# A change to a kernel

A Trainium2 kernel in Tile. Each change is traced through the code before it is run; then its result is given, and at the end why.

## The inputs

From the reference program:

~~~python
D_MODEL = 1024
BATCH = 1
SEQ = 1024
DEPTH = 2
GRID_W = 64
CTX_LEN = 256
N_ATT_HEADS = 4
ATT_HEAD_DIM = 64
ATT_V_DIM = 2 * ATT_HEAD_DIM
QK_WIDTH = N_ATT_HEADS * 2 * ATT_HEAD_DIM
ATT_WIDTH = N_ATT_HEADS * ATT_V_DIM
CONV_WIDTH = D_MODEL // 4
CONV_WIDTH_K = 3
FOURIER_WIDTH = D_MODEL // 4
FOURIER_GROUPS = 4
FOURIER_GROUP_DIM = FOURIER_WIDTH // FOURIER_GROUPS
MIX_WIDTH = ATT_WIDTH + CONV_WIDTH + FOURIER_WIDTH
IN_WIDTH = 2 * QK_WIDTH + ATT_WIDTH + 3 * CONV_WIDTH + FOURIER_WIDTH
SPLITS = (QK_WIDTH, 2 * QK_WIDTH, 2 * QK_WIDTH + ATT_WIDTH,
          2 * QK_WIDTH + ATT_WIDTH + CONV_WIDTH,
          2 * QK_WIDTH + ATT_WIDTH + 2 * CONV_WIDTH,
          2 * QK_WIDTH + ATT_WIDTH + 3 * CONV_WIDTH)
D_FF = 4 * D_MODEL
Q_BLOCK = 128
ROPE_BASE = 10000.0
LN_EPS = 1e-5
RMS_EPS = 1e-5
DEEPNORM_ALPHA = (2 * DEPTH) ** 0.25
DEEPNORM_BETA = (8 * DEPTH) ** -0.25
kernel_name = "hymba_diffattn_conv_fnet_deepnorm_trunk"
def setup_inputs(seed: int = 0) -> dict:
    key = jax.random.key(seed)
    ks = jax.random.split(key, 20)
    f32 = jnp.float32
    D = D_MODEL
    x = jax.random.normal(ks[0], (BATCH, SEQ, D), f32)
    c = jax.random.normal(ks[1], (BATCH, D), f32)
    ctx = jax.random.normal(ks[2], (BATCH, CTX_LEN, D), f32)
    c_ctx = jax.random.normal(ks[3], (D,), f32)
    w_mod = jax.random.normal(ks[4], (DEPTH, D, 6 * D), f32) * D ** -0.5
    b_mod = jax.random.normal(ks[5], (DEPTH, 6 * D), f32) * 0.02
    col_scale = jnp.ones((IN_WIDTH,), f32).at[2 * QK_WIDTH:2 * QK_WIDTH + ATT_WIDTH].set(DEEPNORM_BETA)
    w_in = jax.random.normal(ks[6], (DEPTH, D, IN_WIDTH), f32) * D ** -0.5 * col_scale
    diff_lambda = jax.random.normal(ks[7], (DEPTH, 4, ATT_HEAD_DIM), f32) * 0.1
    subln_w = 1.0 + 0.02 * jax.random.normal(ks[8], (DEPTH, ATT_V_DIM), f32)
    conv_w = jax.random.normal(ks[9], (DEPTH, CONV_WIDTH_K, CONV_WIDTH), f32) * CONV_WIDTH_K ** -0.5
    conv_b = jax.random.normal(ks[10], (DEPTH, CONV_WIDTH), f32) * 0.02
    w_out = jax.random.normal(ks[11], (DEPTH, MIX_WIDTH, D), f32) * MIX_WIDTH ** -0.5 * DEEPNORM_BETA
    ln1_g = 1.0 + 0.02 * jax.random.normal(ks[12], (DEPTH, D), f32)
    ln1_b = 0.02 * jax.random.normal(ks[13], (DEPTH, D), f32)
    w_up = jax.random.normal(ks[14], (DEPTH, D, D_FF), f32) * D ** -0.5 * DEEPNORM_BETA
    w_down = jax.random.normal(ks[15], (DEPTH, D_FF, D), f32) * D_FF ** -0.5 * DEEPNORM_BETA
    ln2_g = 1.0 + 0.02 * jax.random.normal(ks[16], (DEPTH, D), f32)
    ln2_b = 0.02 * jax.random.normal(ks[17], (DEPTH, D), f32)
    return {"x": x, "c": c, "ctx": ctx, "c_ctx": c_ctx, "w_mod": w_mod, "b_mod": b_mod,
            "w_in": w_in, "diff_lambda": diff_lambda, "subln_w": subln_w, "conv_w": conv_w,
            "conv_b": conv_b, "w_out": w_out, "ln1_g": ln1_g, "ln1_b": ln1_b, "w_up": w_up,
            "w_down": w_down, "ln2_g": ln2_g, "ln2_b": ln2_b}
def setup_inputs(seed=0):
    import zlib
    import numpy as np
    out = dict(_drawn_inputs(seed))
    spreads = {}
    factors = {'b_mod': 2.808, 'diff_lambda': 3.539, 'subln_w': 8.0, 'conv_b': 8.0}
    for name, (base, spread) in spreads.items():
        noise = np.random.default_rng([zlib.crc32(name.encode()), seed]).standard_normal(out[name].shape)
        drawn = base * np.exp(spread * noise) if base else spread * noise
        out[name] = __import__('jax').numpy.asarray(drawn.astype(out[name].dtype))
    for name, factor in factors.items():
        out[name] = (out[name] * factor).astype(out[name].dtype)
    return out
~~~

## The kernel

This version passes the check below. Parts that the changes do not touch are left out, as marked.

~~~python
import math
import numpy as np
import concourse.bacc as bacc
import concourse.bass as bass
import concourse.tile as tile
from concourse import mybir
from concourse.bass_utils import run_bass_kernel_spmd
F32 = mybir.dt.float32
F32R = mybir.dt.float32r
AF = mybir.ActivationFunctionType
ALU = mybir.AluOpType
AX = mybir.AxisListType
PSUM = bass.MemoryType.PSUM
DRAM = bass.MemoryType.DRAM
D = 1024
SEQ = 1024
CTX = 256
TOK = SEQ + CTX
DEPTH = 2
NH = 4
FF = 4096
KT = D // 128
NFF = FF // 128
ALPHA = (2 * DEPTH) ** 0.25
SCALE = 64 ** -0.5
LN_EPS = 1e-5
RMS_EPS = 1e-5
Q0, K0, U0, GB0, GC0, FB0 = 0, 4, 8, 10, 12, 14
REST = [(0, 2), (0, 3), (0, 4), (0, 5), (1, 0), (1, 1), (1, 2), (1, 3), (1, 4), (1, 5)]
NREST0 = 3
# ... lines 31 to 37 stand in the diff
PREK = 5
BGS = 3
FILL = 2
MANA = None
LAG = 3
HLOAD = (4, 1)
VLOAD = (2, 0)
SLICES = (3, 5, 8)
SQ = 'scalar'
def host_layout(a):
    a = {k: np.asarray(v) for k, v in a.items()}
# ... lines 49 to 102 left out
def chunks(n):
    out = []
    c = 0
    while c < n:
        out.append((c, min(512, n - c)))
        c += 512
    return out
class Prog:
    def __init__(self, nc, tc, a, out, pools):
        self.nc, self.tc, self.a, self.out = nc, tc, a, out
        self.cp, self.sp, self.pp, self.dp = pools
        self.n = 0
        self.wsrc, self.wrdy = [], []
        self.WQ = 2
# ... lines 117 to 122 stand in the diff
    def s5(self, dt=F32, shape=(128, 1280)):
        return self.sp.tile(list(shape), dt, tag="s5", bufs=self.N5, name=self.nm("a"))
    def s4(self, dt=F32, shape=(128, 1024)):
        return self.sp.tile(list(shape), dt, tag="s4", bufs=self.N4, name=self.nm("b"))
    def sm(self, shape, dt=F32, bufs=4, tag=None):
        tag = tag or "sm" + "x".join(map(str, shape))
        return self.cp.tile(list(shape), dt, tag=tag, bufs=bufs, name=self.nm("c"))
    def cst(self, shape, dt=F32):
        n = self.nm("k")
        return self.cp.tile(list(shape), dt, tag=n, bufs=1, name=n)
    def p3(self):
        t = self.pp.tile([128, 3, 512], F32, tag="p3", bufs=2, name=self.nm("p"))
        return t.rearrange("p a b -> p (a b)")
    def p1(self):
        return self.pp.tile([128, 512], F32, tag="p1", bufs=2, name=self.nm("q"))
    def dr(self, shape, dt=F32):
        n = self.nm("d")
        return self.dp.tile(list(shape), dt, tag=n, bufs=1, name=n)
    def load(self, dst, src):
        if dst.dtype == F32R:
            dst = dst.bitcast(F32)
        self.last_load = self.nc.sync.dma_start(dst, src).ins
    def store(self, dst, src):
        if src.dtype == F32R:
            src = src.bitcast(F32)
        self.sq.dma_start(dst, src)
    def lo(self, out, x, hi, eng=None):
        (eng or self.nc.vector).tensor_tensor(out, x, hi, op=ALU.subtract)
    def mm3(self, out, lh, ll, rh, rl, start, stop):
        mm = self.nc.tensor.matmul
        mm(out, lh, rh, start=start, stop=False)
        mm(out, lh, rl, start=False, stop=False)
        mm(out, ll, rh, start=False, stop=stop)
    def wq_push(self, src, shape, los=None):
        self.wsrc.append((src, shape, los))
    def wq_fill(self, depth):
        while self.wsrc and len(self.wrdy) < depth:
            src, shape, los = self.wsrc.pop(0)
            self.wrdy.append(self.wblock(src, shape, los=los))
    def wget(self):
        self.wq_fill(1)
        return self.wrdy.pop(0)
    def run_bg(self, n):
        while n > 0 and self.bg:
            try:
                n -= next(self.bg[0])
            except StopIteration:
                self.bg.pop(0)
    def flush_bg(self):
# ... lines 172 to 178 stand in the diff
        self.load(c, self.a["cT"])
        self.one = self.cst([128, 2])
        nc.vector.memset(self.one, 1.0)
        self.mhalf = self.cst([128, 10])
        nc.vector.memset(self.mhalf, -0.5)
        self.sT = self.cst([128, KT, 2])
        nc.scalar.activation(self.sT, c, AF.Exp, scale=-1.0)
        nc.vector.tensor_scalar(self.sT, self.sT, 1.0, None, op0=ALU.add)
        nc.vector.reciprocal(self.sT, self.sT)
        nc.vector.tensor_tensor(self.sT, self.sT, c, op=ALU.mult)
# ... lines 189 to 191 left out
        self.modc = self.cst([128, 2, 6, 2, KT])
        self.bmc = self.cst([128, 2, 6, KT])
        self.fold4 = self.cst([4, 2])
        self.grow = {}
# ... lines 196 to 202 left out
    def lam(self):
        nc = self.nc
        dl = self.s4(F32, [128, 2, 4, 64])
        self.load(dl.rearrange("p a b c -> p (a b c)"), self.a["dl"].to_broadcast([128, 512]))
        pr = self.s4(F32, [128, 2, 2, 64])
        dv = dl.rearrange("p a (b two) c -> p a b two c", two=2)
        nc.vector.tensor_tensor(pr, dv[:, :, :, 0], dv[:, :, :, 1], op=ALU.mult)
        sm = self.cst([128, 2, 2])
        nc.vector.reduce_sum(sm, pr, axis=AX.X)
        ex = self.cst([128, 2, 2])
        nc.scalar.activation(ex, sm, AF.Exp)
        self.nlam = self.cst([128, 2])
        nc.vector.tensor_tensor(self.nlam, ex[:, :, 1], ex[:, :, 0], op=ALU.subtract)
        for l in range(2):
# ... lines 217 to 267 stand in the diff
        B = self.cst([128, 2, KT])
        for v in vecs:
            nc.vector.tensor_tensor(A[:, v], self.lnc[:, lc, which], self.modc[:, l, ch + 1, v], op=ALU.mult)
            nc.vector.tensor_tensor(B[:, v], self.lnc[:, lc, which + 1], self.modc[:, l, ch + 1, v], op=ALU.mult)
            nc.vector.tensor_tensor(B[:, v], B[:, v], self.modc[:, l, ch, v], op=ALU.add)
        return A, B
    def first_xmod(self):
        nc = self.nc
        X, raw, wm, pm, rs = [], {}, {}, {}, {}
        def loads(k):
            if k < KT:
                raw[k] = [self.s4(F32, [128, 4, 256]) for _ in range(2)] + [self.s5()]
# ... lines 280 to 328 left out
        ps = [self.p3(), self.p3()]
        self.wq_push(self.a["wi"][0, FB0], [128, KT, 128])
        self.wq_push(self.a["wi"][0, FB0 + 1], [128, KT, 128])
        W = []
        for i in range(KT + 2):
# ... lines 334 to 336 left out
            if i == 1:
                W = [self.wget(), self.wget()]
# ... lines 339 to 346 left out
    def wblock(self, src, shape, eng=None, los=None):
        raw = self.s4(F32, shape)
        self.load(raw, src)
        hi = self.s4(F32R, shape)
        lo = (los or self.s4)(F32R, shape)
        self.nc.scalar.copy(hi, raw)
        self.lo(lo, raw, hi, eng)
        return hi, lo
    def proj(self, X, n, bg=0):
        wh, wl = self.wget()
        self.wq_fill(self.WQ)
        ps = self.p3()
        for c, w in chunks(n):
            if bg:
                self.run_bg(1)
            for kt in range(KT):
                xh, xl = X[kt]
# ... lines 364 to 371 stand in the diff
                yield True
                continue
            c, w = g
            for i in range(2):
                if ps[i] is None:
                    ps[i] = self.p3()
                for kt in range(KT):
                    xh, xl = X[kt]
                    self.mm3(ps[i][:, c:c + w], ws[i][0][:, kt], ws[i][1][:, kt], xh[:, c:c + w], xl[:, c:c + w],
                             kt == 0, kt == KT - 1)
                    if kt % per == per - 1:
                        yield False
        self.ready = ps
# ... lines 385 to 396 left out
        hi = self.s5(F32R)
        lo = self.s5(F32R)
# ... lines 399 to 405 left out
    def vproj(self, X, l, pair):
# ... lines 407 to 409 left out
        for t in range(TOK // 128):
            ps = self.p1()
            sl = slice(128 * t, 128 * t + 128)
# ... lines 413 to 429 left out
        hi = self.s5(F32R)
        lo = self.s5(F32R)
# ... lines 432 to 436 left out
        ps = self.proj(X, n)
# ... lines 438 to 441 left out
        ps = self.proj(X, n)
# ... lines 443 to 454 left out
        ps = self.proj(X, n)
# ... lines 456 to 500 left out
        raw = self.s4(F32, [128, 3, 256])
# ... lines 502 to 505 left out
        cs = []
# ... lines 507 to 546 left out
    def in_proj(self, X, l, PS=None):
# ... lines 548 to 567 left out
        self.WQ = WQ
# ... lines 569 to 572 left out
        self.bg = [self.mod_rest(i) for i in (range(NREST0) if l == 0 else ())]
# ... lines 574 to 578 left out
        st = {}
# ... lines 580 to 610 left out
    def head_load(self, h, l):
# ... lines 612 to 615 left out
        for p in range(2):
# ... lines 617 to 624 left out
            Q.append(q)
            K.append(k)
        return Q, K
    def att_S(self, h, qb, keys, p):
        nc = self.nc
        Q, K = self.heads[h]
        k0 = 128 * keys[0]
        nkey = 128 * len(keys)
        qs = slice(128 * qb, 128 * qb + 128)
        ps = self.p3()
        for c, w in chunks(nkey):
# ... lines 636 to 642 stand in the diff
        e = self.s5()
        self.nc.scalar.activation(e[:, :nkey], ps[:, :nkey], AF.Exp, bias=mx, accum_out=s)
# ... lines 645 to 651 stand in the diff
        nc.gpsimd.tensor_tensor(E[0][:, :nkey], E[1][:, :nkey], E[0][:, :nkey], op=ALU.add)
    def att_T(self, nk, E, aT, b, g):
        nc = self.nc
        w = min(4, nk - 4 * g)
        pt = self.p1().rearrange("p (a q) -> p a q", q=128)
        for i in range(w):
            c = 128 * (4 * g + i)
            nc.tensor.transpose(pt[:, i], E[0][:, c:c + 128], self.ident)
        yield
        bs = slice(128 * b, 128 * b + 128)
# ... lines 662 to 670 left out
        for i, kt in enumerate(keys):
# ... lines 672 to 676 left out
    def att_stat(self, n, oT, sums, m):
# ... lines 678 to 682 left out
        ps = self.p1()
# ... lines 684 to 686 left out
        pv = ps[:, 0:2 * nb].rearrange("p (t two) -> p t two", two=2)[:, :, 0]
# ... lines 688 to 710 left out
        hi = self.s5(F32R)
        lo = self.s5(F32R)
# ... lines 713 to 721 left out
        for _ in self.att_stat(n, oT, sums, m):
            pass
        hi, lo = self.last
# ... lines 725 to 739 left out
    def attention_steps(self, l):
        jobs = []
# ... lines 742 to 748 left out
        st = {}
        tails = []
# ... lines 751 to 769 left out
        for i in range(N + LAG + 1):
            T, L = [], []
            k = i - LAG
            if 0 <= k < N:
                kh, kqb, kkeys, kb, _, klast = jobs[k]
# ... lines 775 to 777 left out
                E = st[k][0]
                T = [self.att_T(nk, E, st["aT", kh, kqb], kb, g) for g in range((nk + 3) // 4)]
            def t(g):
                if g < len(T):
                    next(T[g])
            def c(g):
                if g < len(T):
                    next(T[g], None)
            if i < N:
                h, qb, keys, b, first, last = jobs[i]
                nkey = 128 * len(keys)
                if first:
# ... lines 790 to 796 stand in the diff
            if i == 1:
                v1(6)
                for kt in range(KT):
                    self.wq_push(self.a["wo"][l, kt], [128, D], self.s5)
                self.vh[0] = self.v_load(0)
            run_tails()
            t(0)
            av()
            c(0)
            if i < N:
                e0 = self.att_X(*a0, nkey, S[0])
# ... lines 808 to 827 left out
            if 0 <= k < N:
# ... lines 829 to 831 left out
                elif kh and kqb == 2:
                    tails.append(self.att_fin(l, kh - 1, *st["h", kh - 1]))
        while avq:
            av()
        self.wq_fill(8)
        self.tails = tails
        self.last = self.s5(F32R), self.s5(F32R)
        self.fin = self.att_last(l, *st["h", NH - 1])
    def stats(self, y):
        nc = self.nc
        st = self.sm([128, 2, 6], bufs=3)
        for i in range(2):
# ... lines 844 to 853 stand in the diff
        r, m, _ = self.stats(y)
        self.nc.scalar.activation(y, y, AF.Identity, bias=m, scale=r)
    def bcast(self, ap):
        t = self.s4()
        self.load(t, ap.to_broadcast([128, D]))
        return t
    def to_T(self, ys, A, B, v, X, t0):
        nc = self.nc
        w = 128 * len(ys)
        for kp in range(KT // 2):
            pt = self.p1()
# ... lines 865 to 870 left out
            for k in range(2):
                kt = 2 * kp + k
                hi, lo = X[kt]
                sl = slice(t0, t0 + w)
                pk = pt[:, w * k:w * k + w]
                tk = tmp[:, w * k:w * k + w]
                nc.scalar.activation(hi[:, sl], pk, AF.Identity, bias=B[:, v, kt:kt + 1],
                                     scale=A[:, v, kt:kt + 1])
# ... lines 879 to 881 left out
                else:
                    nc.scalar.activation(tk, pk, AF.Identity, bias=B[:, v, kt:kt + 1],
                                         scale=A[:, v, kt:kt + 1])
                self.lo(lo[:, sl], tk, hi[:, sl], nc.gpsimd)
            yield
    def out_proj(self, l):
        nc = self.nc
        n = TOK if l == 0 else SEQ
        T = n // 128
        W = [self.wget() for kt in range(KT)]
        A, B = self.fold(l, 0, l, 3, (0, 1) if l == 0 else (0,))
# ... lines 893 to 897 left out
        self.yn = {}
        gs = {}
        X2 = []
        ld = {}
# ... lines 902 to 910 left out
        def mload(t, parts=((0, 4, 8), (1, 0, 3))):
# ... lines 912 to 926 left out
        def post(t):
            ps = ld.pop(t)[2]
            v = int(t >= 8)
            if v not in gs:
                gs[v] = self.bcast(self.grow[(l, 2, v)])
            xr = self.s4()
            self.load(xr, self.xres[t])
            y = self.s4()
            nc.vector.tensor_tensor(y, ps[:, :D], gs[v], op=ALU.mult)
            if l:
                nc.gpsimd.tensor_tensor(xr, xr, lg, op=ALU.mult)
                nc.gpsimd.tensor_tensor(xr, xr, lb, op=ALU.add)
                nc.vector.tensor_tensor(y, y, xr, op=ALU.add)
            else:
                nc.vector.scalar_tensor_tensor(y, xr, ALPHA, y, op0=ALU.mult, op1=ALU.add)
            self.layernorm(y)
            self.yn[t] = self.dr([128, D])
            self.store(self.yn[t], y)
            return y
# ... lines 946 to 958 left out
        for _ in self.fin:
            pass
        mms(1, 512, 1)
        for t in range(T):
# ... lines 963 to 969 left out
            if t == T - 1:
                self.wq_fill(2)
            ys[t] = post(t)
            if t == 1:
                X2 += [(self.s5(F32R), self.s5(F32R)) for _ in range(KT)]
            if t % 2 == 0 and t >= 2:
                work.append(self.to_T([ys.pop(t - 2), ys.pop(t - 1)], A, B, int(t - 2 >= 8), X2, 128 * (t - 2)))
        last = self.to_T([ys.pop(T - 2), ys.pop(T - 1)], A, B, int(T - 2 >= 8), X2, 128 * (T - 2))
        while work:
            step()
        if l == 0:
            groups = [(0, 512), (512, 512), None, (1024, 256)]
# ... lines 982 to 988 stand in the diff
                    pass
# ... lines 990 to 1027 stand in the diff
        if W is None:
            W = {0: [self.wget() for i in range(2)]}
            W[1] = W[0]
        self.wq_fill(2)
        for t in range(n // 128):
            sl = slice(128 * t, 128 * t + 128)
            if j == 0:
                self.acc.append(self.s4())
            pair = [self.p1(), self.p1()]
            seq = [(c, range(m)) for c in (0, 512)]
            if m > 2 and t == 0:
                seq = [(0, range(m - 1)), (512, range(m - 1)), (0, range(m - 1, m)), (512, range(m - 1, m))]
            for c, r in seq:
                ps = pair[c // 512]
                for i in r:
                    hh, hl = H[i]
                    wh, wl = W[int(t >= 8)][i]
                    self.mm3(ps, hh[:, sl], hl[:, sl], wh[:, c:c + 512], wl[:, c:c + 512], i == 0, i == m - 1)
                if r[-1] < m - 1:
                    continue
                a = self.acc[t][:, c:c + 512]
                if j == 0:
                    nc.scalar.copy(a, ps)
                else:
                    nc.vector.tensor_tensor(a, ps, a, op=ALU.add)
                if step:
# ... lines 1054 to 1061 stand in the diff
        for j in range(J - 1 - l):
            seq.append(("d", j))
            seq += [("u", f) for f in (2 * j + 3, 2 * j + 4) if f < NFF]
        if l:
            seq.append(("u", NFF - 1))
        return seq
    def mlp_push(self, l):
        self.WQ = 2
        for k, i in self.mlp_seq(l):
            if k == "u":
                self.wq_push(self.a["wu"][l, i], [128, KT, 128])
            else:
# ... lines 1074 to 1161 stand in the diff
        ys = {}
        work = []
        def step(k=1):
            for _ in range(k):
                if work:
                    try:
                        next(work[0])
                    except StopIteration:
                        work.pop(0)
# ... lines 1171 to 1189 left out
        def post(t):
            y = self.acc[t]
            self.layernorm(y)
            ys[t] = y
            resid(t)
            self.cur = t + 1
            if t == 5:
                while work:
                    step()
                self.in_push(l + 1)
                fill.append(self.pre(X, [(0, 512), None, (512, 512), None], FILL))
            if t % 2:
                work.append(pair(t - 1))
        fill = []
        self.cur = 0
        self.down(l, NFF // 2 - 1, self.lastH, n, post=post, W=W, step=tick)
        while len(work) > 1:
            step()
        for f in fill:
            for g in f:
                if not g:
                    step()
        while work:
            step()
# ... lines 1214 to 1220 stand in the diff
             tc.tile_pool(name="dp", bufs=1, space=DRAM) as dp:
            P = Prog(nc, tc, a, out, (cp, sp, pp, dp))
            with tc.manual_schedule():
                P.setup()
                X, PS = P.first_xmod()
            P.anchor = P.last_load
            P.small_loads()
            P.lam()
            P.xres = {t: a["xn"][128 * t:128 * t + 128] for t in range(10)}
# ... lines 1230 to 1236 stand in the diff
                    if step % 5 == 2:
                        X2 = r
                    if step % 5 == 4:
                        X = r
                    step += 1
    return P
def kernel(**inputs):
    arr = host_layout(inputs)
    arr.update(const_arrays())
    nc = bacc.Bacc("TRN2", target_bir_lowering=False, num_devices=1, dynamic_dma_scratch_size=1024)
    a = {k: nc.dram_tensor(k, list(v.shape), F32, kind="ExternalInput").ap() for k, v in arr.items()}
# ... lines 1248 to 1251 left out
~~~

## The check

Each version is built for the chip and then run in the instruction-level simulator with its race detector on. The run must end, and the outputs must be finite and agree with the reference within bounds. A version can fail by a data race, a semaphore race, a deadlock, NaN or inf, wrong values, a read of memory that it has not written, or a refusal by the build. The simulator fills memory that was never written with NaN and refuses most reads of bytes that still belong to an earlier tile. Tile gives a tile its slot at its first write; tiles of one tag take their slots in the order in which the code first writes them, while other ready work may be reordered; a deadlock over slots is found when the kernel is built.

## Change 1, to the kernel above

~~~diff
--- before.py
+++ after.py
@@ -31,7 +31,7 @@
 ORDER = ["k0 u0 u1 F k2 q0 c0 g0 k1 v0 c1 q1 q2 g1 q3 k3 v1", "k0 q0 v0 F u0 c0 g0 k1 q1 u1 c1 g1 k2 q2 k3 q3 v1"]
 WQ = 2
 BG = 4
-BGM = 1
+BGU = (1, 1)
 RY = 1
 PRE = 4
 BGD = 1
@@ -117,6 +117,7 @@
         self.sq = getattr(nc, SQ)
         self.bg = []
         self.modtail = []
+        self.tailq = []
     def nm(self, s):
         self.n += 1
         return f"{s}_{self.n}"
@@ -172,7 +173,8 @@
         while self.bg:
             self.run_bg(1)
         while self.modtail:
-            self.modtail.pop(0)()
+            self.tailq.append(self.modtail.pop(0))
+        self.flush_tails()
     def setup(self):
         nc = self.nc
         c = self.s4(F32, [128, KT, 2])
@@ -217,51 +219,77 @@
             li = 0.8 - 0.6 * math.exp(-0.3 * l)
             nc.vector.tensor_scalar(self.nlam[:, l:l + 1], self.nlam[:, l:l + 1], -li, None, op0=ALU.add)
             nc.vector.tensor_scalar(self.sub[:, l:l + 1], self.sub[:, l:l + 1], 1.0 - li, None, op0=ALU.mult)
-    def mod_rest(self, idx):
+    def mod_jobs(self, idx):
         nc = self.nc
         l, ch = REST[idx]
         vecs = (0, 1) if (l == 0 or ch < 2) else (0,)
-        for q in range(4):
+        acc = {}
+        def job(q, kt):
             cs = slice(256 * q, 256 * q + 256)
-            acc = {v: self.sp.tile([128, 256], F32, tag="ma", bufs=4, name=self.nm("m")) for v in vecs}
-            for kt in range(0, KT, 2):
+            def load():
                 w = self.sp.tile([128, 2, 256], F32, tag="mw", bufs=2, name=self.nm("w"))
                 with self.tc.issue_after(self.anchor):
                     self.load(w, self.a["wmr"][idx, :, kt:kt + 2, cs])
+                return w
+            def run(w):
+                if kt == 0:
+                    acc[q] = {v: self.sp.tile([128, 256], F32, tag="ma", bufs=4, name=self.nm("m")) for v in vecs}
                 for v in vecs:
+                    a = acc[q][v]
                     for i in range(2):
                         s = self.sT[:, kt + i, v:v + 1]
                         if kt + i == 0:
-                            nc.vector.tensor_scalar(acc[v], w[:, i], s, None, op0=ALU.mult)
+                            nc.vector.tensor_scalar(a, w[:, i], s, None, op0=ALU.mult)
                         else:
-                            nc.vector.scalar_tensor_tensor(acc[v], w[:, i], s, acc[v], op0=ALU.mult, op1=ALU.add)
+                            nc.vector.scalar_tensor_tensor(a, w[:, i], s, a, op0=ALU.mult, op1=ALU.add)
                 if kt == 4 and self.modtail:
-                    self.modtail.pop(0)()
-                yield 1
-            self.modtail.append(self.mod_tail(l, ch, q, acc))
+                    self.tailq.append(self.modtail.pop(0))
+                if kt == KT - 2:
+                    self.modtail.append(self.mod_tail(l, ch, q, acc.pop(q)))
+            return load, run
+        return [job(q, kt) for q in range(4) for kt in range(0, KT, 2)]
+    def mod_rest(self, idx):
+        for load, run in self.mod_jobs(idx):
+            run(load())
+            self.flush_tails()
+            yield 1
+    def flush_tails(self):
+        while self.tailq:
+            for _ in self.tailq.pop(0):
+                pass
+    def stream(self, jobs):
+        w = jobs[0][0]()
+        for i, (_, run) in enumerate(jobs):
+            nx = jobs[i + 1][0]() if i + 1 < len(jobs) else None
+            run(w)
+            w = nx
+            yield 1
     def mod_tail(self, l, ch, q, acc):
         nc = self.nc
         cs = slice(256 * q, 256 * q + 256)
         ks = slice(2 * q, 2 * q + 2)
-        def run():
-            for v, a in acc.items():
-                ps = self.p1()
-                if ch in (2, 5):
-                    row = self.sm([1, 256], bufs=2, tag="row")
-                    self.load(row, self.a["bmr"][l, ch:ch + 1, cs])
-                    nc.tensor.matmul(ps[0:2, 0:256], self.one, a, start=True, stop=True)
-                    nc.vector.tensor_tensor(row, ps[0:1, 0:256], row, op=ALU.add)
-                    if (l, ch, v) not in self.grow:
-                        self.grow[(l, ch, v)] = self.dr([1, 1024])
-                    self.store(self.grow[(l, ch, v)][:, cs], row)
-                else:
-                    for i in range(2):
-                        nc.tensor.matmul(ps[:, 2 * i:2 * i + 2], a[:, 128 * i:128 * i + 128], self.one,
-                                         start=True, stop=True)
-                    pv = ps[:, 0:4].rearrange("p (k two) -> p k two", two=2)[:, :, 0]
-                    nc.vector.scalar_tensor_tensor(self.modc[:, l, ch, v, ks], pv, float(ch in (1, 4)),
-                                                   self.bmc[:, l, ch, ks], op0=ALU.add, op1=ALU.add)
-        return run
+        ps = {}
+        for v, a in acc.items():
+            ps[v] = self.p1()
+            if ch in (2, 5):
+                nc.tensor.matmul(ps[v][0:2, 0:256], self.one, a, start=True, stop=True)
+            else:
+                for i in range(2):
+                    nc.tensor.matmul(ps[v][:, 2 * i:2 * i + 2], a[:, 128 * i:128 * i + 128], self.one,
+                                     start=True, stop=True)
+        yield
+        for v in acc:
+            if ch in (2, 5):
+                row = self.sm([1, 256], bufs=2, tag="row")
+                self.load(row, self.a["bmr"][l, ch:ch + 1, cs])
+                nc.vector.tensor_tensor(row, ps[v][0:1, 0:256], row, op=ALU.add)
+                if (l, ch, v) not in self.grow:
+                    self.grow[(l, ch, v)] = self.dr([1, 1024])
+                self.store(self.grow[(l, ch, v)][:, cs], row)
+            else:
+                pv = ps[v][:, 0:4].rearrange("p (k two) -> p k two", two=2)[:, :, 0]
+                nc.vector.scalar_tensor_tensor(self.modc[:, l, ch, v, ks], pv, float(ch in (1, 4)),
+                                               self.bmc[:, l, ch, ks], op0=ALU.add, op1=ALU.add)
     def fold(self, l, which, lc, ch, vecs):
         nc = self.nc
         A = self.cst([128, 2, KT])
@@ -364,8 +392,9 @@
                 self.mm3(ps[:, c:c + w], wh[:, kt], wl[:, kt], xh[:, c:c + w], xl[:, c:c + w],
                          kt == 0, kt == KT - 1)
         return ps
-    def pre(self, X, groups, per):
+    def pre(self, X, groups, per, ahead=0):
         ws = [self.wget() for _ in range(2)]
+        self.wq_fill(ahead)
         ps = [None, None]
         for g in groups:
             if g is None:
@@ -636,7 +665,7 @@
             ks = slice(k0 + c, k0 + c + w)
             nc.tensor.matmul(ps[:, c:c + w], Q[p][:, qs], K[p][0][:, ks], start=True, stop=False)
             nc.tensor.matmul(ps[:, c:c + w], Q[p][:, qs], K[p][1][:, ks], start=False, stop=True)
-        mx = self.sm([128, 1], bufs=12)
+        mx = self.sm([128, 1], bufs=16)
         nc.vector.reduce_max(mx, ps[:, :nkey], axis=AX.X, negate=True)
         return ps, mx
     def att_X(self, ps, mx, nkey, s):
@@ -645,7 +674,7 @@
         return e
     def att_mix(self, l, nkey, E, S):
         nc = self.nc
-        cf = self.sm([128, 1], bufs=12)
+        cf = self.sm([128, 1], bufs=16)
         nc.vector.reciprocal(cf, S[1])
         nc.vector.scalar_tensor_tensor(cf, cf, self.nlam[:, l:l + 1], S[0], op0=ALU.mult, op1=ALU.mult)
         nc.gpsimd.tensor_scalar(E[1][:, :nkey], E[1][:, :nkey], cf, 0.0, op0=ALU.mult, op1=ALU.add)
@@ -790,7 +819,7 @@
                     st["h", h] = (self.s5(), self.sm([128, 10], bufs=3, tag="sums"),
                                   self.sm([128, 10], bufs=3, tag="mrow"))
                 sums = st["h", h][1]
-                S = [sums[:, qb + b:qb + b + 1], self.sm([128, 1], bufs=12)]
+                S = [sums[:, qb + b:qb + b + 1], self.sm([128, 1], bufs=16)]
                 a0 = self.att_S(h, qb + b, keys, 0)
             if i == 0:
                 v1(5)
@@ -844,10 +873,10 @@
             nc.vector.bn_stats(st[:, i], y[:, 512 * i:512 * i + 512])
         mv = self.sm([128, 2], bufs=4, tag="mv")
         nc.vector.bn_aggr(mv, st)
-        r = self.sm([128, 1], bufs=12)
+        r = self.sm([128, 1], bufs=16)
         nc.vector.tensor_scalar(r, mv[:, 1:2], LN_EPS, None, op0=ALU.add)
         nc.gpsimd.tensor_tensor(r, r, self.mhalf[:, 0:1], op=ALU.pow)
-        m = self.sm([128, 1], bufs=12)
+        m = self.sm([128, 1], bufs=16)
         nc.vector.scalar_tensor_tensor(m, mv[:, 0:1], -1.0, r, op0=ALU.mult, op1=ALU.mult)
         return r, m, mv[:, 0:1]
     def layernorm(self, y):
@@ -982,7 +1011,7 @@
         else:
             groups = [(0, 512), (512, 256), None, (768, 256)]
         k = 0
-        for f in self.pre(X2, groups, PRE):
+        for f in self.pre(X2, groups, PRE, 1):
             k += 1
             if f:
                 for _ in last:
@@ -990,38 +1019,30 @@
             elif k >= PREK:
                 next(last, None)
         return X2
-    def resid_rows(self, l, T):
+    def resid_jobs(self, l, T):
         nc = self.nc
         self.X2d = {t: self.dr([128, D]) for t in range(T)}
-        for q in range(2):
-            G = [[self.sp.tile([128, 256], F32, tag="ma", bufs=4, name=self.nm("m")) for _ in range(2)]
-                 for _ in range(2)]
-            for i in range(2):
-                cs = slice(512 * q + 256 * i, 512 * q + 256 * i + 256)
-                for j in range(2):
-                    self.load(G[j][i], self.a["lnr"][l, j:j + 1, cs].to_broadcast([128, 256]))
+        G = {}
+        def job(q, t):
             cs = slice(512 * q, 512 * q + 512)
-            for t in range(T):
+            def load():
+                if q not in G:
+                    G[q] = [[self.sp.tile([128, 256], F32, tag="ma", bufs=4, name=self.nm("m")) for _ in range(2)]
+                            for _ in range(2)]
+                    for i in range(2):
+                        c = slice(512 * q + 256 * i, 512 * q + 256 * i + 256)
+                        for j in range(2):
+                            self.load(G[q][j][i], self.a["lnr"][l, j:j + 1, c].to_broadcast([128, 256]))
                 w = self.sp.tile([128, 2, 256], F32, tag="mw", bufs=2, name=self.nm("w"))
-                with self.tc.issue_after(self.anchor):
-                    self.load(w.rearrange("p a b -> p (a b)"), self.yn[t][:, cs])
+                self.load(w.rearrange("p a b -> p (a b)"), self.yn[t][:, cs])
+                return w
+            def run(w):
                 for i in range(2):
-                    nc.vector.tensor_tensor(w[:, i], w[:, i], G[0][i], op=ALU.mult)
-                    nc.vector.tensor_tensor(w[:, i], w[:, i], G[1][i], op=ALU.add)
-                nc.gpsimd.dma_start(self.X2d[t][:, cs], w.rearrange("p a b -> p (a b)"))
-                yield RY
-    def up(self, X2, l, f, n, split=False):
-        nc = self.nc
-        ps = self.ready.pop(0) if f < 2 else self.proj(X2, n)
-        r = self.s5()
-        hi, lo = self.s5(F32R), self.s5(F32R)
-        for c, w in chunks(n) if split else [(0, n)]:
-            s = slice(c, c + w)
-            nc.scalar.activation(r[:, s], ps[:, s], AF.Relu)
-            nc.scalar.activation(hi[:, s], r[:, s], AF.Square)
-            nc.gpsimd.tensor_tensor(r[:, s], r[:, s], r[:, s], op=ALU.mult)
-            self.lo(lo[:, s], r[:, s], hi[:, s])
-        return hi, lo
+                    nc.vector.tensor_tensor(w[:, i], w[:, i], G[q][0][i], op=ALU.mult)
+                    nc.vector.tensor_tensor(w[:, i], w[:, i], G[q][1][i], op=ALU.add)
+                self.store(self.X2d[t][:, cs], w.rearrange("p a b -> p (a b)"))
+            return load, run
+        return [job(q, t) for q in range(2) for t in range(T)]
     def down(self, l, j, H, n, post=None, W=None, step=None):
         nc = self.nc
         m = len(H)
@@ -1054,8 +1075,6 @@
                     step()
             if post:
                 post(t)
-            elif l == 0 or t % 2:
-                self.run_bg(BGD)
     def mlp_seq(self, l):
         seq = [("u", 0), ("u", 1), ("u", 2)]
         J = NFF // 2
@@ -1074,88 +1093,263 @@
                 for e in range(2):
                     self.wq_push(self.a["wd"][l, 2 * i + e], [128, D])
     def mlp(self, X2, l):
+        with self.tc.manual_schedule():
+            self.mlp_steps(X2, l)
+    def wload(self):
+        if self.wsrc:
+            src, shape, _ = self.wsrc.pop(0)
+            raw = self.s4(F32, shape)
+            self.load(raw, src)
+            self.wraw.append(raw)
+    def wconv(self):
+        if self.wraw:
+            raw = self.wraw.pop(0)
+            hi, lo = self.s4(F32R, raw.shape), self.s4(F32R, raw.shape)
+            self.nc.scalar.copy(hi, raw)
+            self.lo(lo, raw, hi)
+            self.wrdy.append((hi, lo))
+    def mlp_steps(self, X2, l):
         nc = self.nc
         n = TOK if l == 0 else SEQ
+        T = n // 128
+        nd = NFF // 2 - 1 - l
         self.acc = []
-        self.WQ = 2
+        self.gs = {}
+        self.wraw = []
+        self.anchor = self.last_load
         H = {}
-        seq = self.mlp_seq(l)
-        nd = NFF // 2 - 1 - l
-        lastf = []
-        self.gs = {}
+        los = []
+        jobs = self.resid_jobs(l, T)
+        if l == 0:
+            for i in range(NREST0, len(REST)):
+                jobs += self.mod_jobs(i)
+        bg = self.stream(jobs)
+        tails = []
+        def lo():
+            if los:
+                los.pop(0)()
+        def evac(f, ps, split=False):
+            r, hi, lw = self.s5(), self.s5(F32R), self.s5(F32R)
+            H[f] = hi, lw
+            for c, w in chunks(n) if split else [(0, n)]:
+                s = slice(c, c + w)
+                nc.scalar.activation(r[:, s], ps[:, s], AF.Relu)
+                nc.scalar.activation(hi[:, s], r[:, s], AF.Square)
+                nc.gpsimd.tensor_tensor(r[:, s], r[:, s], r[:, s], op=ALU.mult)
+                los.append(lambda s=s: self.lo(lw[:, s], r[:, s], hi[:, s]))
+        def back(k=1):
+            for _ in range(k):
+                next(bg, None)
+        def tail():
+            while self.tailq:
+                tails.append(self.tailq.pop(0))
+            for f in list(tails):
+                if next(f, 0) == 0:
+                    tails.remove(f)
+        def u(f, tasks, split=False):
+            wh, wl = self.wrdy.pop(0)
+            ps = self.p3()
+            h = 0
+            for c, w in chunks(n):
+                for k0 in (0, 4):
+                    for kt in range(k0, k0 + 4):
+                        xh, xl = X2[kt]
+                        self.mm3(ps[:, c:c + w], wh[:, kt], wl[:, kt], xh[:, c:c + w], xl[:, c:c + w],
+                                 kt == 0, kt == KT - 1)
+                    for g in tasks.get(h, ()):
+                        g()
+                    h += 1
+                if split and c + w < n:
+                    evac_part(f, ps, c, w)
+            while tails:
+                tail()
+            if split:
+                evac_part(f, ps, c, w)
+            else:
+                evac(f, ps)
+        def evac_part(f, ps, c, w):
+            if f not in H:
+                H[f] = self.s5(F32R), self.s5(F32R), self.s5()
+            hi, lw, r = H[f]
+            s = slice(c, c + w)
+            nc.scalar.activation(r[:, s], ps[:, s], AF.Relu)
+            nc.scalar.activation(hi[:, s], r[:, s], AF.Square)
+            nc.gpsimd.tensor_tensor(r[:, s], r[:, s], r[:, s], op=ALU.mult)
+            los.append(lambda: self.lo(lw[:, s], r[:, s], hi[:, s]))
+        def d(j, tasks, post=None):
+            W = [self.wrdy.pop(0) for _ in range(2)]
+            Hj = [H.pop(2 * j), H.pop(2 * j + 1)]
+            for t in range(T):
+                sl = slice(128 * t, 128 * t + 128)
+                if j == 0:
+                    self.acc.append(self.s4())
+                for c in (0, 512):
+                    ps = self.p1()
+                    for i in range(2):
+                        self.mm3(ps, Hj[i][0][:, sl], Hj[i][1][:, sl], W[i][0][:, c:c + 512], W[i][1][:, c:c + 512],
+                                 i == 0, i == 1)
+                    a = self.acc[t][:, c:c + 512]
+                    if j == 0:
+                        nc.scalar.copy(a, ps)
+                    else:
+                        nc.vector.tensor_tensor(a, ps, a, op=ALU.add)
+                if post:
+                    post(t)
+                for g in tasks.get(t, ()):
+                    g()
+        xr = {}
+        def rload(t):
+            if t < T:
+                xr[t] = self.s4()
+                self.load(xr[t], self.X2d[t])
         def fold_res(t):
-            v = int(t >= 8)
-            if v not in self.gs:
-                self.gs[v] = self.bcast(self.grow[(l, 5, v)])
-            xr = self.s4()
-            self.load(xr, self.X2d[t])
-            y = self.acc[t]
-            nc.gpsimd.tensor_tensor(y, y, self.gs[v], op=ALU.mult)
-            nc.vector.scalar_tensor_tensor(y, xr, ALPHA, y, op0=ALU.mult, op1=ALU.add)
-        for k, i in seq:
-            if k == "u":
-                if l and i == NFF - 2:
-                    W = self.parts(R)
-                    R = self.scaled(l, (NFF - 2, NFF - 1), eng=nc.vector)
-                H[i] = self.up(X2, l, i, n, l and i == NFF - 1)
-                if i == BGS:
-                    self.anchor = self.last_load
-                    self.bg = [self.resid_rows(l, n // 128)]
-                    if l == 0:
-                        self.bg += [self.mod_rest(i) for i in range(NREST0, len(REST))]
-                if i >= BGS:
-                    self.run_bg(BGM)
-                if i == NFF - 3:
-                    self.flush_bg()
-            else:
-                if l and i == nd - 1:
-                    self.gs[0] = self.bcast(self.grow[(l, 5, 0)])
-                    R = self.scaled(l, (NFF - 4, NFF - 3))
-                self.down(l, i, (H.pop(2 * i), H.pop(2 * i + 1)), n, post=fold_res if i == nd - 1 else None)
-        self.lastH = [H.pop(i) for i in range(2 * nd, NFF)]
-        if l:
-            self.lastW = W + self.parts(R, self.s5)
-    def scaled(self, l, fs, v=0, eng=None):
-        raws = []
-        for f in fs:
+            if t < T:
+                y = self.acc[t]
+                nc.gpsimd.tensor_tensor(y, y, self.gs[int(t >= 8)], op=ALU.mult)
+            if t:
+                y = self.acc[t - 1]
+                nc.vector.scalar_tensor_tensor(y, xr.pop(t - 1), ALPHA, y, op0=ALU.mult, op1=ALU.add)
+                rload(t + 1)
+        R, S = [], []
+        def rawload(f):
             raw = self.s4()
             self.load(raw, self.a["wd"][l, f])
-            (eng or self.nc.gpsimd).tensor_tensor(raw, raw, self.gs[v], op=ALU.mult)
-            raws.append(raw)
-        return raws
-    def parts(self, raws, al=None):
-        W = []
-        for raw in raws:
-            hi, lo = [(al or self.s4)(F32R, [128, D]) for _ in range(2)]
-            self.nc.scalar.copy(hi, raw)
-            self.lo(lo, raw, hi)
-            W.append((hi, lo))
-        return W
-    def finish_last(self, l):
+            R.append(raw)
+        def rawmul(eng):
+            raw = R.pop(0)
+            eng.tensor_tensor(raw, raw, self.gs[0], op=ALU.mult)
+            S.append(raw)
+        self.lastW = []
+        def rawconv():
+            raw = S.pop(0)
+            hi, lw = self.s4(F32R, [128, D]), self.s4(F32R, [128, D])
+            nc.scalar.copy(hi, raw)
+            self.lo(lw, raw, hi)
+            self.lastW.append((hi, lw))
+        ld, cv = self.wload, self.wconv
+        v, p = nc.vector, nc.gpsimd
+        ready = self.ready
+        while len(self.wrdy) < 1:
+            ld()
+            cv()
+        evac(0, ready[0])
+        evac(1, ready[1])
+        ld()
+        ld()
+        nh = 6 if l == 0 else 4
+        if l == 0:
+            u(2, {0: [cv, lo], 1: [cv, lo, ld], 3: [cv], 4: [ld]})
+        else:
+            u(2, {0: [cv, lo], 1: [cv, lo, ld], 2: [cv], 3: [ld]})
+        NB = BGU[l]
+        for j in range(nd):
+            last = j == nd - 1
+            if last:
+                self.gs[0] = self.bcast(self.grow[(l, 5, 0)])
+                if l == 0:
+                    self.gs[1] = self.bcast(self.grow[(l, 5, 1)])
+                rload(0)
+                rload(1)
+                tk = {2: [cv], 3: [lo]}
+                if l:
+                    tk[T - 2] = [lambda: rawload(NFF - 4)]
+                    tk[T - 1] = [lambda: fold_res(T), lambda: rawload(NFF - 3)]
+                else:
+                    tk[T - 1] = [lambda: fold_res(T)]
+                d(j, tk, fold_res)
+                break
+            d(j, {2: [cv], 3: [lo], T - 3: [ld], T - 2: [ld]})
+            b = lambda: back(NB)
+            if l == 0:
+                u(2 * j + 3, {0: [cv], 1: [b, tail], 2: [cv, lo, tail], 3: [ld, b, tail], 4: [b, tail], 5: [tail]})
+                u(2 * j + 4, {0: [b, lo, tail], 1: [cv, tail], 2: [b, tail], 3: [ld, b, tail], 4: [b, tail], 5: [tail]})
+            else:
+                u(2 * j + 3, {0: [cv], 1: [b], 2: [cv, lo, ld], 3: [b]})
+                u(2 * j + 4, {0: [b, lo], 1: [cv], 2: [ld, b], 3: []})
+        if l == 0:
+            for _ in bg:
+                while tails or self.tailq:
+                    tail()
+            self.flush_bg()
+            u(NFF - 1, {0: [lo, lambda: rawload(NFF - 2), lambda: rawload(NFF - 1)], 1: [lambda: rawmul(p)],
+                        2: [lambda: rawmul(p)], 3: [rawconv], 4: [rawconv, lo], 5: [lo]}, True)
+            while los:
+                lo()
+            self.lastH = [H.pop(NFF - 2), H.pop(NFF - 1)[:2]]
+            return
+        u(NFF - 3, {0: [ld, lo, lambda: rawmul(v)], 1: [lambda: rawmul(v), rawconv], 2: [rawconv], 3: [cv]})
+        u(NFF - 2, {0: [lo, lambda: rawload(NFF - 2)], 1: [lambda: rawload(NFF - 1)], 2: [lambda: rawmul(v)],
+                    3: [lambda: rawmul(v)]})
+        u(NFF - 1, {0: [lo, rawconv], 1: [rawconv], 3: [lo]}, True)
+        self.finish_last(l, [H[f][:2] for f in range(NFF - 4, NFF)], lo)
+    def finish_last(self, l, H, lo):
         nc = self.nc
         T = SEQ // 128
         lg = self.bcast(self.a["lnr"][l, 2:3])
         lb = self.bcast(self.a["lnr"][l, 3:4])
-        def post(t):
+        W = self.lastW
+        P = {}
+        halves = (slice(0, 512), slice(512, 1024))
+        def mm(t, c, r):
+            sl = slice(128 * t, 128 * t + 128)
+            if (t, c) not in P:
+                P[t, c] = self.p1()
+            for i in r:
+                self.mm3(P[t, c], H[i][0][:, sl], H[i][1][:, sl], W[i][0][:, c:c + 512], W[i][1][:, c:c + 512],
+                         i == 0, i == 3)
+        def fin1(t):
+            r, mv = st.pop(t)
+            m = self.sm([128, 1], bufs=16)
             y = self.acc[t]
-            r, m, mu = self.stats(y)
-            o = self.s4()
-            if t < T - 1:
-                nc.scalar.activation(y, y, AF.Identity, bias=m, scale=r)
-                nc.gpsimd.tensor_tensor(o, y, lg, op=ALU.mult)
-                nc.vector.tensor_tensor(o, o, lb, op=ALU.add)
-                self.store(self.out[128 * t:128 * t + 128], o)
-                return
-            for c in (slice(0, 512), slice(512, 1024)):
-                nc.vector.scalar_tensor_tensor(y[:, c], y[:, c], mu, lg[:, c], op0=ALU.subtract, op1=ALU.mult)
-            for c in (slice(0, 512), slice(512, 1024)):
-                nc.vector.scalar_tensor_tensor(o[:, c], y[:, c], r, lb[:, c], op0=ALU.mult, op1=ALU.add)
-                self.store(self.out[128 * t:128 * t + 128, c], o[:, c])
-        self.down(l, NFF // 2 - 1, self.lastH, SEQ, post=post, W=[self.lastW])
+            nc.vector.scalar_tensor_tensor(m, mv[:, 0:1], -1.0, r, op0=ALU.mult, op1=ALU.mult)
+            nc.scalar.activation(y, y, AF.Identity, bias=m, scale=r)
+            o[t] = self.s4()
+            nc.gpsimd.tensor_tensor(o[t], y, lg, op=ALU.mult)
+        def fin2(t):
+            nc.vector.tensor_tensor(o[t], o[t], lb, op=ALU.add)
+            self.store(self.out[128 * t:128 * t + 128], o.pop(t))
+        st, o = {}, {}
+        for t in range(T):
+            y = self.acc[t]
+            s6 = self.sm([128, 2, 6], bufs=3)
+            if t == 0:
+                mm(0, 0, range(3))
+                mm(0, 512, range(3))
+                lo()
+            for k, c in enumerate((0, 512)):
+                mm(t, c, range(3, 4) if t == 0 else range(4))
+                nc.vector.tensor_tensor(y[:, c:c + 512], P.pop((t, c)), y[:, c:c + 512], op=ALU.add)
+                nc.vector.bn_stats(s6[:, k], y[:, c:c + 512])
+                if k == 0 and t:
+                    fin1(t - 1)
+                if k == 0 and t > 1:
+                    fin2(t - 2)
+            if t == T - 1:
+                fin2(t - 1)
+            mv = self.sm([128, 2], bufs=4, tag="mv")
+            nc.vector.bn_aggr(mv, s6)
+            r = self.sm([128, 1], bufs=16)
+            nc.vector.tensor_scalar(r, mv[:, 1:2], LN_EPS, None, op0=ALU.add)
+            nc.gpsimd.tensor_tensor(r, r, self.mhalf[:, 0:1], op=ALU.pow)
+            st[t] = r, mv
+        x = self.s4()
+        for c in halves:
+            nc.vector.scalar_tensor_tensor(y[:, c], y[:, c], mv[:, 0:1], lg[:, c], op0=ALU.subtract, op1=ALU.mult)
+        for c in halves:
+            nc.vector.scalar_tensor_tensor(x[:, c], y[:, c], r, lb[:, c], op0=ALU.mult, op1=ALU.add)
+            self.store(self.out[128 * t:128 * t + 128, c], x[:, c])
     def finish(self, l):
         nc = self.nc
         n = TOK
-        W = {v: self.parts(self.scaled(l, (NFF - 2, NFF - 1), v), self.s5 if v else self.s4) for v in range(2)}
+        W = {0: self.lastW, 1: []}
+        for f in (NFF - 2, NFF - 1):
+            raw = self.s4()
+            self.load(raw, self.a["wd"][l, f])
+            nc.gpsimd.tensor_tensor(raw, raw, self.gs[1], op=ALU.mult)
+            hi, lo = self.s5(F32R, [128, D]), self.s5(F32R, [128, D])
+            nc.scalar.copy(hi, raw)
+            self.lo(lo, raw, hi)
+            W[1].append((hi, lo))
         X = []
         A, B = self.fold(l + 1, 2, l, 0, (0, 1))
         xres = {}
@@ -1214,7 +1408,7 @@
         self.xres = xres
         return X
 def build(nc, a, out, upto=99):
-    Prog.N5, Prog.N4 = 25, 21
+    Prog.N5, Prog.N4 = 25, 20
     with tile.TileContext(nc, schedule_with_timeline_sim=True) as tc:
         with tc.tile_pool(name="cp", bufs=1) as cp, tc.tile_pool(name="sp", bufs=1) as sp, \
              tc.tile_pool(name="pp", bufs=1, space=PSUM) as pp, \
@@ -1230,7 +1424,7 @@
             step = 0
             for l in range(DEPTH):
                 for f in (lambda: P.in_proj(X, l, PS if l == 0 else None), lambda: P.attention(l), lambda: P.out_proj(l),
-                          lambda: P.mlp(X2, l), lambda: P.finish_last(l) if l else P.finish(l)):
+                          lambda: P.mlp(X2, l), lambda: None if l else P.finish(l)):
                     if step >= upto:
                         return P
                     r = f()
~~~

### Trace

1. Hunks in order.
- Constants: `BGM` goes, `BGU = (1, 1)` comes.
- `tailq` is new. `flush_bg` moves `modtail` entries to it and drains it.
- `mod_rest` becomes `mod_jobs` (load/run pairs, tags `mw` x2 and `ma` x4), plus `stream`, which loads one job ahead. `mod_tail` becomes a generator holding one `p1` bank per vector across a `yield`.
- `pre` gains `ahead`, with 1 passed from `out_proj`.
- `[128, 1]` smalls go from 12 to 16 slots.
- `resid_rows` becomes `resid_jobs`; `up`, `scaled` and `parts` go.
- `mlp` is hand ordered under `manual_schedule`, with `wload`/`wconv`. `finish_last` is rewritten and called from `mlp_steps`; `finish` builds `W` itself.
- `N4` goes from 21 to 20.

2. Weight queue, layer 0: does each `wrdy.pop(0)` get the right block? The sequence is u0 u1 u2 d0 u3 u4 d1 ..., with two blocks per d. `pre` takes u0 and u1; `wq_fill(1)` leaves u2. Two `ld()` fetch d0a and d0b. `u(2)` pops u2, converts d0a (h0) and d0b (h1), loads u3 (h1), converts it (h3), and loads u4 (h4). `d(0)` pops d0a and d0b, converts u4 at t=2, and loads d1a and d1b at t=7 and 8. `u(3)` pops u3, converts d1a and d1b, and loads u5; `u(4)` pops u4, converts u5, and loads u6. The next trip starts in the same state. At j=13, u29 and u30 leave d14a, d14b, u31; `d(14)` and `u(31)` take exactly those. In layer 1, d13 is last, u30 is converted in it, and u31 is loaded at h0 of u29 and converted at h3. Every pop matches.

3. `s4` slots, limit 20: can a first write wait on something emitted later? Layer 0, end of `d(j)`: acc 10, d weights 4, u(2j+3) 2, u(2j+4) 2 with its raw freed, new raws 2, so 20. At t=2 before that raw frees: 10+4+2+1+2=19. In `u` the peak is 19. Last d: 10+4+2, plus two `gs` and two `xr`, is 20; `rload(t+1)` comes after the `scalar_tensor_tensor` that last reads `xr[t-1]`. `u(31)`: 10+2+2+2 raws, conversions peaking at 19. Layer 1, d13: 8+4+2+1+2 is 17, u30's raw 18, conversion 20 then 19, `rawload(28)` 20. `u(29)` peaks at 20 at `cv`, and `u(31)` stays within 20. `finish_last`: 8+8+`lg`+`lb` is 18, two `o` make 20, and `fin2(t-2)` precedes the next `fin1`. The limit is met, never passed.

4. `s5`, limit 25: X2 is 16. `evac(0)` and `evac(1)` bring 22; their `lo` calls free both `r` tiles, giving 20. `evac(2)` 23; `lo` at t=3 gives 22, and d0 ends at 18. Layer 1, `u(31)`: 16 + H28, H29, H30 (6) + three from `evac_part` = 25, provided r30 is freed first; `0: [lo, rawconv]` does that at h0, before `evac_part` after h1. In `finish`, lastH 4, `W[1]` 4 and a new X of 16 are 24.

5. Is every `lo` written before its matmul? d(j) reads H[2j] and H[2j+1]. H[2j] is closed by `3: [lo]` in the preceding d, H[2j+1] by `lo` at h0 of u(2j+2). Split `u(31)`, layer 1: h0 pops f30's entry, h3 the first chunk's, and `lo()` in `finish_last` the second's, after `range(3)` and before index 3. Layer 0 drains with `while los`. The lambda in `evac` binds `s=s`; in `evac_part` `s` is local to one call. The three-tuple order is hi, lw, r, and `[:2]` drops r.

6. Background counts. Layer 0 has 20 residual jobs and 7·16=112 modulation jobs, 132. Each trip runs 3+4=7 jobs, 98 over j=0..13; the rest run in `for _ in bg`. The last d needs `grow[(0,5,v)]`, from jobs 20 to 35; its last tail enters `tailq` at job 38, long before. X2d is complete at job 19, j=2. Layer 1 has 16 jobs at 4 per trip, done by j=3. No read precedes its producer.

7. PSUM: `p3` takes 6 banks and `p1` 2. A tail takes both `p1` banks. Can a second tail, or d, ask before the DVE reads? A new entry comes once in four jobs, in layer 0 each `b` is followed by `tail` in its own list, and `while tails: tail()` ends each `u` before d. `next(f, 0)` gives None at the yield and 0 at the end, so removal is correct. `ready` is evacuated before `u(2)` takes a `p3`. In `finish_last` two banks are open in t=0, and each is added before the next `mm` on it; start falls on i==0 and stop on i==3.

8. `ma`, 4 slots: `stream` calls the load of job (1, 0) before `run` of (0, T-1). That load writes four G[1] tiles into slots which G[0] still holds, and the last G[0] readers are emitted afterwards. Is this a cycle? The sync queue stops at the G[1] load until DVE runs job (0, T-1). That run needs only its own `w`, loaded earlier on the same queue, and G[0]. Earlier DVE work needs only loads already issued. The later `w` load lies behind G[1], and nothing in the run needs it. With per-engine order the wait ends. It is an inverted order in one tag, and would matter only if the builder demanded release in trace order across engines, which the printed lines do not show. `acc` of q+2 comes after the first half of q's tail, so it closes.

9. `mw`: the load of i+2 follows `run(i)`, so two slots suffice. X2d stores go out on the ACT queue and are read back by `rload` through DRAM tiles that Tile tracks; the Trainium skill says the same queue does not order DMAs, so this rests on the tracked semaphore.

10. Operands: GpSimd touches only SBUF in `fold_res`, `rawmul` and `evac`, as the Trainium skill's PSUM page requires. PSUM is read by ACT or DVE, one PSUM input each. Space: one `s4` slot less saves 4096 B, and the smalls grow by four small tiles. Names: `lastW`, `lastH`, and `gs[1]` for `finish` are set in layer 0.

11. `finish_last` arithmetic: m=-mean·r, Identity gives y·r+m, then lg and lb. The last tile uses (y-mean)·lg, then ·r+lb. The last trip stores o[5], then o[6]; x covers tile 7. All rows are written.

12. Other phases run with 20 `s4` slots, and part of their lines are left out. The riskiest new access is the G[1] load of step 8, closed by `run(w)` needing only a tile loaded earlier. No certain fault appears; the forecast is a pass, with a slot deadlock as the remaining risk.

Verdict before the run: it passes the check (chance of passing: 70 in 100).

### Result

The version passed the check.

## Why change 1 passed

A near version deadlocked:

~~~text
DeadlockException: Deadlock detected!
Tile q_2063_12578 (needed by I-12579, InstMatmult from kernel.py::278) is waiting for a slot of tag 'p1' of pool 'pp' (bufs=2); all of that tag's slots are held by q_2061_12570, q_2062_12574.
Tile w_2044_12509 (needed by I-12510, InstDMACopy from kernel.py::145) is waiting for a slot of tag 'mw' of pool 'sp' (bufs=2); all of that tag's slots are held by w_2041_12500, w_2042_12504.
Tile m_2043_12506 (needed by I-12507, InstTensorScalarPtr from kernel.py::242) is waiting for a slot of tag 'ma' of pool 'sp' (bufs=4); all of that tag's slots are held by m_2023_12438, m_2028_12455, m_2033_12472, m_2038_12489.
[cut]
~~~

From that version to this one:

~~~diff
--- before.py
+++ after.py
@@ -1210,5 +1210,5 @@
                 y = self.acc[t - 1]
                 nc.vector.scalar_tensor_tensor(y, xr.pop(t - 1), ALPHA, y, op0=ALU.mult, op1=ALU.add)
-            rload(t + 2)
+                rload(t + 1)
         R, S = [], []
         def rawload(f):
@@ -1269,5 +1269,6 @@
         if l == 0:
             for _ in bg:
-                pass
+                while tails or self.tailq:
+                    tail()
             self.flush_bg()
             u(NFF - 1, {0: [lo, lambda: rawload(NFF - 2), lambda: rawload(NFF - 1)], 1: [lambda: rawmul(p)],
~~~

The riskiest place is the drain after the last down block. Of 132 background jobs, 98 run inside the trips; 34 remain for `for _ in bg:`, and there nothing but the loop body emits a tail before `flush_bg`, while `ma` has four slots.

The near version had `pass` in that loop, so tails piled up in `tailq` until `flush_bg`. By count, two (1,3) tails go first; q_2061 and q_2062 fit them. Their matmuls free those accumulators, but the DVE reads that would free the two `p1` slots stand behind the write of m_2043 in the manual order. That write waits for an `ma` slot. The four held, m_2023 to m_2038, are spaced five names apart, as one accumulator and four `mw` tiles make; they fit the four quarters of (1,4). The first would be freed by the matmul into q_2063, which waits for `p1`. The ring closes. w_2044 waits because w_2041 and w_2042 have readers at or behind the stuck write. This pairing is likely: the message gives holders, not quarters.

`while tails or self.tailq:` with `tail()` emits each tail whole before the next job, so at most two single-vector accumulators live. The slot limits come from the code and the message. The `rload` change is not shown as a cause of this message: in layer 0 an extra tile would stall sync until `xr[0]` is read.

On a chip. No chip run of this version is shown, and a pass in the simulator leaves that open.

The trace in hindsight. The forecast was right, but no step tested the place that nearly broke. Step 6 found that "the rest run in `for _ in bg`" without asking how tails drain there; step 7 covers only the tails inside `u`. Its general check of `tail` does carry over to the new loop.

Step 7 is false in "A tail takes both `p1` banks": with `else (0,)`, the tails of (1,2) to (1,5) take one; of the tails in `mlp_steps`, only those of (0,5), (1,0) and (1,1) take two.

The build settles step 8's doubt about the G[1] load, and the slot doubt of step 12. The counts of steps 2, 3, 4, 6 and 11 hold on recounting, but for step 3's 19 in layer 0's `u(31)`: `gs[0]` is last read at h2, so the peak is 18. Step 5's rule for d(j) is false for j=0, which has no preceding d: `u(2)` closes H[0] by `lo` at h0 and H[1] by `lo` at h1, so its conclusion still holds. Step 12 left the other phases to lines left out.

To carry over. When deferred tails release accumulator slots under a manual order, check every loop that runs the jobs, the final drain included, for a tail emitted before the next accumulators need those slots.
